# A change to a kernel

A Trainium2 kernel in Tile for eight cores. Each change is traced through the code before it is run; then its result is given, and at the end why.

## The inputs

From the reference program:

~~~python
D_MODEL = 2048
BATCH = 1
SEQ = 256
DEPTH = 1
CHUNK = 64
EPS = 1e-6
MIX_WIDTH = D_MODEL
RET_HEAD_DIM = 128
RET_WIDTH = MIX_WIDTH // 2
RET_HEADS = RET_WIDTH // RET_HEAD_DIM
ROPE_BASE = 10000.0
SWA_HEAD_DIM = 64
SWA_WIDTH = MIX_WIDTH - RET_WIDTH
SWA_HEADS = SWA_WIDTH // SWA_HEAD_DIM
SWA_GQA_RATIO = 8
SWA_KV_HEADS = SWA_HEADS // SWA_GQA_RATIO
SWA_WINDOW = 128
WINDOW_CHUNKS = SWA_WINDOW // CHUNK
RET_COLS = 4 * RET_WIDTH
SWA_Q_COLS = SWA_HEADS * SWA_HEAD_DIM
SWA_KV_COLS = SWA_KV_HEADS * SWA_HEAD_DIM
SWA_COLS = SWA_Q_COLS + 2 * SWA_KV_COLS
IN_COLS = RET_COLS + SWA_COLS
D_FF = ((8 * D_MODEL // 3 + 255) // 256) * 256
CONV_WIDTH = 3
NEG_INF = -1e30
kernel_name = "hybrid_retention_swa_sink_convglu"
_drawn_inputs = setup_float32
def setup_float32(seed: int = 0) -> dict:
    key = jax.random.key(0)
    ks = jax.random.split(key, 13)
    f32 = jnp.float32
    nrm = lambda k, shape: jax.random.normal(k, shape, f32)
    return {
        "x": nrm(ks[0], (BATCH, SEQ, D_MODEL)),
        "ln1": 1.0 + 0.02 * nrm(ks[1], (DEPTH, D_MODEL)),
        "w_in": nrm(ks[2], (DEPTH, D_MODEL, IN_COLS)) * D_MODEL ** -0.5,
        "b_swa": 0.02 * nrm(ks[3], (DEPTH, SWA_COLS)),
        "ret_gn": 1.0 + 0.02 * nrm(ks[4], (DEPTH, RET_WIDTH)),
        "sinks": nrm(ks[5], (DEPTH, SWA_HEADS)),
        "w_out": nrm(ks[6], (DEPTH, MIX_WIDTH, D_MODEL)) * MIX_WIDTH ** -0.5,
        "ln2": 1.0 + 0.02 * nrm(ks[7], (DEPTH, D_MODEL)),
        "w_ffn_in": nrm(ks[8], (DEPTH, D_MODEL, 2 * D_FF)) * D_MODEL ** -0.5,
        "conv_w": nrm(ks[9], (DEPTH, CONV_WIDTH, D_FF)) * CONV_WIDTH ** -0.5,
        "conv_b": 0.02 * nrm(ks[10], (DEPTH, D_FF)),
        "w_ffn_out": nrm(ks[11], (DEPTH, D_FF, D_MODEL)) * D_FF ** -0.5,
        "ln_f": 1.0 + 0.02 * nrm(ks[12], (D_MODEL,)),
    }
def setup_float32(seed=0):
    import zlib
    import numpy as np
    out = dict(_drawn_inputs(seed))
    spreads = {}
    factors = {'ln1': 2.961,
     'b_swa': 12.85,
     'ret_gn': 6.66,
     'sinks': 64.0,
     'ln2': 10.507,
     'conv_b': 14.99,
     'ln_f': 8.467}
    for name, (base, spread) in spreads.items():
        noise = np.random.default_rng([zlib.crc32(name.encode()), seed]).standard_normal(out[name].shape)
        drawn = base * np.exp(spread * noise) if base else spread * noise
        out[name] = __import__('jax').numpy.asarray(drawn.astype(out[name].dtype))
    for name, factor in factors.items():
        out[name] = (out[name] * factor).astype(out[name].dtype)
    return out
def setup_inputs():
    return {k: jnp.asarray(v).astype(jnp.bfloat16) for k, v in setup_float32(0).items()}
~~~

## The kernel

This version passes the check below. Lines that stand in the diff are not repeated here, as marked.

~~~python
import contextlib
import ml_dtypes
import numpy as np
import concourse.bass as bass
from concourse import mybir
from concourse.kernels.custom_comms.operand import DstId, remote_transfer
from concourse.libnrt import PhysicalAddress, get_dma_mask_from_physical, logical_to_physical_core_id
ACT = mybir.ActivationFunctionType
ALU = mybir.AluOpType
AXX = mybir.AxisListType.X
BF = mybir.dt.bfloat16
F32 = mybir.dt.float32
R8 = ("core_a", "core_b", "hbm")
C8 = ("hbm", "core_a", "core_b")
EPS = 1e-6
D = 2048
KT = 16
KI = 8
FS = 704
NB = 6
def col_block(r):
    return (r % 2) * 4 + r // 2
def input_shard_spec():
    return {
        "x": (None, None, "hbm"),
        "w_in": (None, "hbm", None),
        "ln1": (None, "hbm"),
        "ret_gn": (None, R8),
        "sinks": (None, R8),
        "w_out": (None, None, C8),
        "ln2": (None, C8),
        "conv_w": (None, None, R8),
        "conv_b": (None, R8),
        "w_ffn_out": (None, None, C8),
        "ln_f": (C8,),
    }
def _tables():
    half = 64
    inv = 10000.0 ** (-np.arange(half, dtype=np.float64) / half)
    ang = np.arange(256, dtype=np.float64)[:, None] * inv[None, :]
    cs = np.stack([np.cos(ang), np.sin(ang)], axis=1)
    cs = cs.reshape(2, 128, 2, 64).transpose(1, 0, 2, 3).reshape(128, 256).astype(np.float32)
    lg = np.log1p(-np.exp2(-5.0 - np.arange(8, dtype=np.float64)))
    i = np.arange(128)
    dist = np.abs(i[:, None] - i[None, :])
    ok = (i[:, None] // 64) <= (i[None, :] // 64)
    sc = 128.0 ** -0.5
    diag = np.exp(lg[:, None, None] * dist) * ok * sc
    off = np.exp(lg[:, None, None] * (128 + i[None, None, :] - i[None, :, None])) * sc
    dec = np.concatenate([off, diag], axis=2).astype(np.float32)
    dec = dec.reshape(8 * 128, 256)
    ident = np.eye(128, dtype=np.float32)
    im = np.zeros((128, 640), np.float32)
    im[0, :64] = 1
    im[1, 64:128] = 1
    NEG = -1e30
    im[0, 128 + 192 : 128 + 256] = NEG
    im[0, 384 + 192 : 384 + 256] = NEG
    im[1, 384 + 64 : 384 + 128] = NEG
    return cs, dec, ident, im
def kernel(tc, ins, outs):
    nc = tc.nc
    cs_np, dec_np, id_np, im_np = _tables()
    bf = lambda a: a.astype(ml_dtypes.bfloat16)
    tf_d = nc.inline_tensor(np.concatenate([cs_np, id_np], axis=1), name="tf_tab")
    id_d = nc.inline_tensor(bf(id_np), name="id_tab")
    im_d = nc.inline_tensor(bf(im_np), name="im_tab")
    dec_d = nc.inline_tensor(bf(dec_np), name="dec_tab")
    x = ins["x"]
    w_in = ins["w_in"]
    pid_sp = nc.sync.partition_id()
    pid_e = nc.tensor.partition_id()
    POOL = mybir.EngineType.Pool
    SYNC = mybir.DependencyInfo(mybir.DependencyClass.Sync, mybir.DependencyReason.DATA)
    with contextlib.ExitStack() as es:
        wp = es.enter_context(tc.sbuf_pool(name="weights", bufs=1))
# ... lines 77 to 87 stand in the diff
        vec = cp.tile([64, 128], BF, name="vec")
        nc.sync.dma_start(out=xn[0][:], in_=x[0, 0:128, :])
# ... lines 90 to 112 stand in the diff
        cs = tf[:, 0:256].rearrange("p (h a c) -> p h a c", h=2, a=2)
        idf = tf[:, 256:384]
        dec = cp.tile([128, 256], BF, name="dec")
        later(dec[:], dec_d[bass.ds(pid_sp * 128, 128), :])
        im_t = cp.tile([128, 640], BF, name="im")
        im = im_t[:]
        later(im, im_d[:, :])
        bsw = cp.tile([128, 256], BF, name="bsw")
        kvh = pid_sp // 4
        later(bsw[:, 0:128], ins["b_swa"][0, bass.ds(pid_sp * 128, 128)].partition_broadcast(128))
        for a in range(2):
            later(bsw[:, 128 + 64 * a : 192 + 64 * a], ins["b_swa"][0, bass.ds(kvh * 64 + (1024 + 128 * a), 64)].partition_broadcast(128))
        gnb = cp.tile([128, 128], BF, name="gnb")
        later(gnb[:], ins["ret_gn"][0, :].partition_broadcast(128))
        snk = cp.tile([128, 2], BF, name="snk")
        later(snk[:], ins["sinks"][0, :].partition_broadcast(128))
        n_tables = len(queue)
        wo = wp.tile([128, KT, 256], BF, name="wo")
# ... lines 131 to 141 stand in the diff
            for k0 in range(0, 16, 4):
# ... lines 143 to 150 stand in the diff
        nc.vector.memset(ones_b[:], 1.0)
        ones_f = cp.tile([128, 128], F32, name="ones_f")
        nc.vector.memset(ones_f[:], 1.0)
        nhalf = cp.tile([128, 2], F32, name="nhalf")
        nc.vector.memset(nhalf[:], -0.5)
        def rsqrt_into(out, ms):
            return nc.gpsimd.tensor_tensor(out=out, in0=ms, in1=nhalf[:, 0 : ms.shape[1]], op=ALU.pow)
        ssqr = sp.tile([128, 2], F32, name="ssqr")
        prec = [sp.tile([128, 768], BF, name=f"prec{h}") for h in range(2)]
        mixall = [sp.tile([128, 8, 2, 128], BF, name=f"mixall{h}") for h in range(2)]
        hall = [sp.tile([128, 8, 2, 128], BF, name=f"hall{h}") for h in range(2)]
        sqall = [sp.tile([128, 8], F32, name=f"sqall{h}") for h in range(2)]
        gall = [[sp.tile([128, 8, 2, 128], BF, name=f"gall{h}{i}") for i in range(3)] for h in range(2)]
# ... lines 164 to 171 stand in the diff
            node = arm.logical - arm.logical % 8
            pa = PhysicalAddress.from_phys(logical_to_physical_core_id(node + rank, 0, trn_type="TRN2"))
            return pa, get_dma_mask_from_physical(arm.pa.phys, pa.phys)
        def to_partner(dst, src, sem):
            for arm in tc.SwitchCoreId([POOL], n=128):
                pa, mask = core_of(arm, arm.logical % 8 ^ 1)
                nq = bin(mask).count("1")
                cc.remote_dma_fused(
                    [remote_transfer(dst_ids=[DstId(rid=pa.rid, pnc=pa.pnc)], dma_engine_mask=mask, remote_sem=cc.sems[sem].sem, src=src, dst=dst)]
                )
            cc.wait_inc(cc.sems[sem], nq, acquire=[dst])
        def allgather(dst, src, sem):
            n = cc.remote_dma_broadcast_einops(dst, src, remote_sem=cc.sems[sem], repeat="R p f -> S p R f")
            cc.wait_inc(cc.sems[sem], n, acquire=[dst])
        ssq = sp.tile([128, 2], F32, name="ssq")
        xT = []
        for h in range(2):
# ... lines 189 to 208 stand in the diff
        issue(n_tables)
        for h in range(2):
            c = sp.tile([128, 2, 64], F32, name=f"csr{h}")
# ... lines 212 to 228 stand in the diff
            last = k == KI - 1
            nc.tensor.matmul(PO[h][:], lhsT=lt, rhs=win[:, k, 0:4, bass.ds(oth, 128)], start=st, stop=last)
            nc.tensor.matmul(P2[h][:, 256:384], lhsT=lt, rhs=win[:, k, 4, bass.ds(oth, 128)], start=st, stop=last, **sk)
            kv = win[:, k, 5, :].rearrange("p (a c) -> p a c", a=2)
            nc.tensor.matmul(P2[h][:, 128:256], lhsT=lt, rhs=kv[:, :, bass.ds(kvc, 64)], start=False, stop=False, **sk)
            nc.tensor.matmul(P2[h][:, 0:128], lhsT=lt, rhs=win[:, k, 4, bass.ds(own, 128)], start=False, stop=False, **sk)
# ... lines 235 to 241 stand in the diff
            sk = dict(skip_group_check=True)
            nc.tensor.matmul(P1[h][:].rearrange("p g c -> p (g c)"), lhsT=idb, rhs=prec[h][:, 0:512], start=False, stop=True, **sk)
            nc.tensor.matmul(P2[h][:, 0:128], lhsT=idb, rhs=prec[h][:, 640:768], start=False, stop=False, **sk)
            nc.tensor.matmul(P2[h][:, 128:256], lhsT=idb, rhs=prec[h][:, 512:640], start=False, stop=True, **sk)
# ... lines 246 to 255 stand in the diff
            A = tp.tile([128, 2, 2, 64], F32, tag="rA", name=f"rA{h}")
            B = tp.tile([128, 2, 2, 64], F32, tag="rB", name=f"rB{h}")
            f4 = lambda t: t[:].rearrange("p a b c -> p (a b) c")
            nc.vector.tensor_tensor(out=f4(A), in0=qk, in1=csr[h][:, 0, :].unsqueeze(1).to_broadcast([128, 4, 64]), op=ALU.mult)
            nc.vector.tensor_tensor(out=f4(B), in0=qk, in1=csr[h][:, 1, :].unsqueeze(1).to_broadcast([128, 4, 64]), op=ALU.mult)
            rot = tp.tile([128, 2, 2, 64], BF, tag="rot", name=f"rot{h}")
            nc.vector.tensor_tensor(out=rot[:, :, 0, :], in0=A[:, :, 0, :], in1=B[:, :, 1, :], op=ALU.subtract)
            nc.gpsimd.tensor_tensor(out=rot[:, :, 1, :], in0=A[:, :, 1, :], in1=B[:, :, 0, :], op=ALU.add)
            v = sp.tile([128, 128], BF, name=f"vN{h}")
            nc.scalar.activation(v[:], P[:, 256:384], ACT.Copy, scale=rs1[h])
            vN.append(v)
# ... lines 267 to 280 stand in the diff
            pt = tp.tile([128, 2, 128], BF, tag="rpt", name=f"rpt{h}")
            j0 = 1 - h
            nc.vector.tensor_tensor(out=pt[:, j0:, :], in0=sps[:, j0:, :], in1=dec[:].rearrange("p (a b) -> p a b", a=2)[:, j0:, :], op=ALU.mult)
            yield
            gg = tp.tile([128, 128], F32, tag="gg", name=f"gg{h}")
# ... lines 286 to 292 stand in the diff
            st = tp.tile([128, 6], F32, tag="bnst", name=f"bnst{h}")
            nc.vector.bn_stats(st[:], ops[:])
            mv = tp.tile([128, 2], F32, tag="bnmv", name=f"bnmv{h}")
            nc.vector.bn_aggr(mv[:], st[:])
            ve = tp.tile([128, 1], F32, tag="bnve", name=f"bnve{h}")
            nc.vector.tensor_scalar(out=ve[:], in0=mv[:, 1:2], scalar1=EPS, scalar2=None, op0=ALU.add)
            rg = tp.tile([128, 1], F32, tag="bnrg", name=f"bnrg{h}")
            rsqrt_into(rg[:], ve[:])
            oc = tp.tile([128, 128], F32, tag="oc", name=f"oc{h}")
            nc.vector.scalar_tensor_tensor(out=oc[:], in0=ops[:], scalar=mv[:, 0:1], in1=sg[:], op0=ALU.subtract, op1=ALU.mult)
# ... lines 303 to 311 stand in the diff
            s = sp.tile([128, 5, 64], BF, name=f"sw{h}")
            sv = s[:].rearrange("p a b -> p (a b)")
            nc.vector.scalar_tensor_tensor(out=sv[:, 0:128], in0=P[:, 0:128], scalar=rs1[h], in1=bsw[:, 0:128], op0=ALU.mult, op1=ALU.add)
            nc.vector.scalar_tensor_tensor(out=sv[:, 192:320], in0=P[:, 128:256], scalar=rs1[h], in1=bsw[:, 128:256], op0=ALU.mult, op1=ALU.add)
# ... lines 316 to 322 stand in the diff
            nc.vector.tensor_copy(qz[0:64, 0, :], tps[0:64, 0, :])
            nc.vector.tensor_copy(qz[64:128, 1, :], tps[64:128, 0, :])
            kk = sp.tile([128, 128], BF, name=f"skT{h}")
            nc.scalar.copy(kk[:], tps[:, 1, :])
            kT_s.append(kk)
# ... lines 328 to 334 stand in the diff
                    nc.tensor.matmul(sps[:, hd, 64:128], lhsT=qz[:, hd, :], rhs=kT_s[0][:, 64:128], start=False, stop=False, skip_group_check=True)
                nc.tensor.matmul(sps[:, hd, 128:256], lhsT=qz[:, hd, :], rhs=kk[:], start=False, stop=True, skip_group_check=True)
            m0 = tp.tile([128, 2], F32, tag="m0", name=f"m0{h}")
            nc.vector.reduce_max(m0[:], sps[:, :, c0:256], axis=AXX)
            nm = tp.tile([128, 2], F32, tag="nm", name=f"nm{h}")
            nc.vector.scalar_tensor_tensor(out=nm[:], in0=m0[:], scalar=-0.125, in1=nsnk[:], op0=ALU.mult, op1=ALU.min)
            es_ = tp.tile([128, 2], F32, tag="es", name=f"es{h}")
            nc.gpsimd.tensor_tensor(out=es_[:], in0=nm[:], in1=snkf[:], op=ALU.add)
            yield
            den = tp.tile([128, 2], F32, tag="den", name=f"den{h}")
            p = p_sb[h]
            pc = 0 if h == 0 else 64
            for hd in range(2):
                nc.scalar.activation(p[:, hd, pc:], sps[:, hd, c0:256], ACT.Exp, bias=nm[:, hd : hd + 1], scale=0.125, accum_out=den[:, hd : hd + 1])
            ex = tp.tile([128, 2], F32, tag="ex", name=f"ex{h}")
            nc.scalar.activation(ex[:], es_[:], ACT.Exp)
            dn = tp.tile([128, 2], F32, tag="dn", name=f"dn{h}")
            nc.vector.tensor_tensor(out=dn[:], in0=den[:], in1=ex[:], op=ALU.add)
# ... lines 353 to 359 stand in the diff
                    nc.tensor.transpose(pps[:, hd, b, :], p[:, hd, 128 * b : 128 * b + 128], idb)
                if hd == 0:
                    nc.vector.tensor_copy(pT[:, hd], pps[:, hd])
# ... lines 363 to 385 stand in the diff
                project(1, k - LAG)
        send(0)
# ... lines 388 to 447 stand in the diff
            ss = tp.tile([128, 1], F32, tag="ss2", name=f"ss2{h}")
            nc.vector.reduce_sum(ss[:], sqall[h][:], axis=AXX)
            ms = tp.tile([128, 1], F32, tag="ms2", name=f"ms2{h}")
            nc.vector.tensor_scalar(out=ms[:], in0=ss[:], scalar1=1.0 / D, scalar2=EPS, op0=ALU.mult, op1=ALU.add)
            r = tp.tile([128, 1], F32, tag="r2", name=f"r2{h}")
# ... lines 453 to 459 stand in the diff
            rs2b.append(b)
        gT = [sp.tile([128, NB, 128], BF, name=f"gT{h}") for h in range(2)]
        aS = [sp.tile([128, NB, 130], BF, name=f"aS{h}") for h in range(2)]
        nc.vector.memset(aS[0][:, :, 0:2], 0.0)
# ... lines 464 to 472 stand in the diff
                        nc.tensor.matmul(ps[:, ab, :], lhsT=wf[:, kof[i], ab, 128 * b : 128 * b + 128], rhs=hall[h][:, i // 2, i % 2, :], start=i == 0, stop=i == KT - 1)
                pa, pbb = ps[:, 0, :], ps[:, 1, :]
            else:
                for i in range(KT):
                    nc.tensor.matmul(ps[:, 0, :], lhsT=wl[:, kof[i]].rearrange("p a c -> p (a c)"), rhs=hall[h][:, i // 2, i % 2, :], start=i == 0, stop=i == KT - 1)
                pa, pbb = ps[0:64, 0, :], ps[64:128, 0, :]
            if b == 0:
                norm2(h)
            rb = rs2b[h][:] if b < 5 else rs2b[h][64:128, :]
            a = aS[h]
            nc.vector.tensor_tensor(out=a[0:w, b, 2:130], in0=pa, in1=rs2b[h][0:w, :], op=ALU.mult)
            if h:
                nc.vector.tensor_copy(a[0:w, b, 0:2], aS[0][0:w, b, 128:130])
            bs = tp.tile([128, 128], BF, tag="bs", bufs=4, name=f"bs{h}{b}")
            nc.vector.tensor_tensor(out=bs[0:w, :], in0=pbb, in1=rb, op=ALU.mult)
            y = tp.tile([128, 128], F32, tag="cy", bufs=3, name=f"cy{h}{b}")
            cw = lambda j: vt[0:w, 2 + 6 * j + b : 3 + 6 * j + b]
            nc.vector.tensor_scalar(out=y[0:w, :], in0=a[0:w, b, 0:128], scalar1=cw(0), scalar2=cw(3), op0=ALU.mult, op1=ALU.add)
            y1 = tp.tile([128, 128], F32, tag="cy1", bufs=3, name=f"cy1{h}{b}")
            nc.vector.scalar_tensor_tensor(out=y1[0:w, :], in0=a[0:w, b, 1:129], scalar=cw(1), in1=y[0:w, :], op0=ALU.mult, op1=ALU.add)
            y2 = tp.tile([128, 128], F32, tag="cy2", bufs=3, name=f"cy2{h}{b}")
            nc.vector.scalar_tensor_tensor(out=y2[0:w, :], in0=a[0:w, b, 2:130], scalar=cw(2), in1=y1[0:w, :], op0=ALU.mult, op1=ALU.add)
            ge = tp.tile([128, 128], BF, tag="ge", bufs=4, name=f"ge{h}{b}")
            nc.scalar.activation(ge[0:w, :], y2[0:w, :], ACT.Gelu)
            nc.vector.tensor_tensor(out=gT[h][0:w, b, :], in0=ge[0:w, :], in1=bs[0:w, :], op=ALU.mult)
            if b % 2:
                i = b // 2
                allgather(gall[h][i][:].rearrange("p r a b -> p r (a b)"), gT[h][:, b - 1 : b + 1, :].rearrange("p a b -> p (a b)"), [6, 7, 8][i] + 3 * h)
        gh = [sp.tile([128, 4, 128], BF, name=f"gh{h}") for h in range(2)]
        def ffn_out(h):
# ... lines 503 to 509 stand in the diff
                    nc.tensor.matmul(ps[:], lhsT=gall[h][b // 2][:, r, b % 2, :], rhs=wu[:, r, b, :], start=False, stop=False)
            for m in range(4):
                nc.tensor.matmul(ps[:], lhsT=gh[h][:, m, :], rhs=wuh[:, m, :], start=False, stop=m == 3)
            z = sp.tile([128, 256], BF, name=f"z{h}")
            zs = sp.tile([128, 1], F32, name=f"zs{h}")
            jk = tp.tile([128, 256], BF, tag="jk", name=f"jk{h}")
            nc.scalar.activation(jk[:], ps[:], ACT.Square, accum_out=zs[:])
            nc.vector.tensor_tensor(out=z[:], in0=ps[:], in1=lnf[:], op=ALU.mult)
            total = {}
            for r in range(8):
                src_pa, dst_pa = (PhysicalAddress.from_phys(logical_to_physical_core_id(q, 0, trn_type="TRN2")) for q in (r, 0))
                total[r] = bin(get_dma_mask_from_physical(src_pa.phys, dst_pa.phys)).count("1")
            n = 2 * sum(total.values())
            for arm in tc.SwitchCoreId([POOL], n=128):
                me = arm.logical % 8
                pa, mask = core_of(arm, 0)
                sem = cc.sems[15 + h].sem
                for src, dst in ((z[:], fin[h][:, me, :]), (zs[:], finq[h][:, me : me + 1])):
                    cc.remote_dma_fused([remote_transfer(dst_ids=[DstId(rid=pa.rid, pnc=pa.pnc)], dma_engine_mask=mask, remote_sem=sem, src=src, dst=dst)])
                if me:
                    for _ in range(n // 16):
                        cc.remote_dma_fused([remote_transfer(dst_ids=[DstId(rid=arm.pa.rid, pnc=arm.pa.pnc)], dma_engine_mask=0xFFFF, remote_sem=sem)])
            cc.wait_inc(cc.sems[15 + h], n, acquire=[fin[h][:], finq[h][:]])
        def final(h):
            zq = tp.tile([128, 1], F32, tag="zq", name=f"zq{h}")
            nc.vector.reduce_sum(zq[:], finq[h][:], axis=AXX)
            zm = tp.tile([128, 1], F32, tag="zm", name=f"zm{h}")
            nc.vector.tensor_scalar(out=zm[:], in0=zq[:], scalar1=1.0 / D, scalar2=EPS, op0=ALU.mult, op1=ALU.add)
            zr = tp.tile([128, 1], F32, tag="zr", name=f"zr{h}")
            rsqrt_into(zr[:], zm[:])
            yo = sp.tile([128, 2, 4, 256], BF, name=f"yo{h}")
            for r in range(8):
                c = col_block(r)
                dst = yo[:, c // 4, c % 4, :]
                if r % 2:
                    nc.scalar.activation(dst, fin[h][:, r, 0:256], ACT.Copy, scale=zr[:])
                else:
                    nc.vector.tensor_scalar(out=dst, in0=fin[h][:, r, 0:256], scalar1=zr[:], scalar2=None, op0=ALU.mult)
            for q in range(2):
                eng = nc.scalar if q else nc.sync
                eng.dma_start(out=outs[0][0, 128 * h : 128 * h + 128, 1024 * q : 1024 * q + 1024], in_=yo[:, q].rearrange("p a b -> p (a b)"))
        ffn_in(0, 0)
        ffn_in(0, 1)
        ffn_in(1, 0)
        ffn_in(0, 2)
        ffn_in(1, 1)
        ffn_in(0, 3)
        ffn_in(1, 2)
        for k0 in range(0, 16, 4):
            nc.vector.tensor_copy(wl[:, k0 : k0 + 4], wf[:, k0 : k0 + 4, :, 640:704])
        ffn_in(0, 4)
        ffn_in(0, 5)
        ffn_in(1, 3)
        ffn_in(1, 4)
        ffn_in(1, 5)
        ffn_out(0)
        ffn_out(1)
        final(0)
        final(1)
~~~

## The check

Each version is built for the chip and then run in the instruction-level simulator with its race detector on. The run must end, and the outputs must be finite and agree with the reference within bounds. A version can fail by a data race, a semaphore race, a deadlock, NaN or inf, wrong values, a read of memory that it has not written, or a refusal by the build. The simulator fills memory that was never written with NaN and refuses most reads of bytes that still belong to an earlier tile. Tile gives a tile its slot at its first write; tiles of one tag take their slots in the order in which the code first writes them, while other ready work may be reordered; a deadlock over slots is found when the kernel is built.

## Change 1, to the kernel above

~~~diff
--- before.py
+++ after.py
@@ -77,11 +77,10 @@
         cp = es.enter_context(tc.sbuf_pool(name="consts", bufs=1))
         sp = es.enter_context(tc.sbuf_pool(name="acts", bufs=1))
         tp = es.enter_context(tc.sbuf_pool(name="tmp", bufs=2))
-        pp = es.enter_context(tc.psum_pool(name="ps", bufs=4))
-        def pm(shape, dt, name):
-            return pp.tile(shape, dt, tag="m", name=name)
-        def pb(shape, dt, name):
-            return pp.tile(shape, dt, tag="p", name=name)
+        pp = es.enter_context(tc.psum_pool(name="ps", bufs=1))
+        es.enter_context(tc.manual_schedule(engines={mybir.EngineType.PE, mybir.EngineType.SP, POOL}))
+        def bank(i, shape, dt, name):
+            return pp.tile(shape, dt, tag=f"bank{i}", name=name)
         xn = [sp.tile([128, 1024], BF, name=f"xn{h}") for h in range(2)]
         idb_t = cp.tile([128, 128], BF, name="idb")
         idb = idb_t[:]
@@ -90,23 +89,24 @@
         nc.scalar.dma_start(out=xn[1][:], in_=x[0, 128:256, :])
         nc.sync.dma_start(out=idb, in_=id_d[:, :])
         nc.scalar.dma_start(out=vec[0:8, :], in_=ins["ln1"][0, :].rearrange("(k p) -> k p", p=128))
-        nc.gpsimd.memset(vec[32:64, :], 0.0)
+        nc.vector.memset(vec[32:64, :], 0.0)
         win = wp.tile([128, KI, 6, 256], BF, tag="big", name="win")
         pair = pid_sp // 2
         wsrc = w_in[0, :, 0:5120].rearrange("(k p) (g m c) -> k p g m c", p=128, m=4, c=256)
         for k in range(KI):
+            if k % 2 == 0:
+                nc.sync.dma_start(out=win[:, k : k + 2, 5, :], in_=w_in[0, 128 * k : 128 * k + 256, 5120:5376].rearrange("(k p) c -> p k c", p=128))
             nc.sync.dma_start(out=win[:, k, 0:5, :], in_=wsrc[k, :, :, bass.ds(pair, 1), :].rearrange("p g m c -> p (g m) c"))
-            if k % 2:
-                nc.sync.dma_start(out=win[:, k - 1 : k + 1, 5, :], in_=w_in[0, 128 * k - 128 : 128 * k + 128, 5120:5376].rearrange("(k p) c -> p k c", p=128))
         queue = []
         def later(dst, src):
             queue.append((dst, src))
-        gate = [None]
+        gate = []
         def issue(n):
             for dst, src in queue[:n]:
                 d = nc.sync.dma_start(out=dst, in_=src)
-                if gate[0] is not None:
-                    tc.add_manual_dep(d.ins, gate[0].ins.name, SYNC, reason="load after an exchange")
+                for g in gate:
+                    tc.add_manual_dep(d.ins, g.ins.name, SYNC, reason="load after an exchange")
+                gate.clear()
             del queue[:n]
         tf = cp.tile([128, 384], F32, name="tf")
         later(tf[:], tf_d[:, :])
@@ -131,11 +131,11 @@
         for k0 in range(0, 16, 4):
             later(wo[:, k0 : k0 + 4, :], ins["w_out"][0, 128 * k0 : 128 * k0 + 512, :].rearrange("(k p) c -> p k c", p=128))
         later(vec[32:34, :], ins["ln2"][0, :].rearrange("(k p) -> k p", p=128))
-        for j in range(4):
-            src = ins["conv_w"][0, j, :] if j < 3 else ins["conv_b"][0, :]
-            r = 34 + 6 * j
-            later(vec[r : r + 5, :], src[0:640].rearrange("(k p) -> k p", p=128))
-            later(vec[r + 5 : r + 6, 0:64], src[640:704].unsqueeze(0))
+        cw6 = vec[34:52, :].rearrange("(j k) c -> j k c", k=6)
+        later(cw6[:, 0:5, :], ins["conv_w"][0, :, 0:640].rearrange("j (k p) -> j k p", p=128))
+        later(cw6[:, 5, 0:64], ins["conv_w"][0, :, 640:704])
+        later(vec[52:57, :], ins["conv_b"][0, 0:640].rearrange("(k p) -> k p", p=128))
+        later(vec[57:58, 0:64], ins["conv_b"][0, 640:704].unsqueeze(0))
         n_out = len(queue) - n_tables
         wf = wp.tile([128, KT, 2, FS], BF, name="wf")
         for c0, c1 in ((0, 256), (256, 512), (512, 704)):
@@ -143,8 +143,10 @@
                 for ab in range(2):
                     src = ins["w_ffn_in"][0, 128 * k0 : 128 * k0 + 512, bass.ds(pid_sp * FS + (5632 * ab + c0), c1 - c0)]
                     later(wf[:, k0 : k0 + 4, ab, c0:c1], src.rearrange("(k p) c -> p k c", p=128))
+        lnf = cp.tile([128, 256], BF, name="lnf")
+        later(lnf[:], ins["ln_f"][:].partition_broadcast(128))
         vt0 = cp.tile([128, 8], F32, name="vt0")
-        vps = pm([128, 8], BF, "vps")
+        vps = bank(6, [128, 8], BF, "vps")
         nc.tensor.transpose(vps[:], vec[0:8, :], idb[0:8, 0:8])
         nc.vector.tensor_copy(vt0[:], vps[:])
         ones_b = cp.tile([128, 1], BF, name="ones_b")
@@ -164,8 +166,8 @@
         fin = [sp.tile([128, 8, 256], BF, name=f"fin{h}") for h in range(2)]
         finq = [sp.tile([128, 8], F32, name=f"finq{h}") for h in range(2)]
         for h in range(2):
-            nc.gpsimd.memset(fin[h][:], 0.0)
-            nc.gpsimd.memset(finq[h][:], 0.0)
+            nc.vector.memset(fin[h][:], 0.0)
+            nc.vector.memset(finq[h][:], 0.0)
         shared = [ssqr, *prec, *mixall, *hall, *sqall, *gall[0], *gall[1], *fin, *finq]
         cc = es.enter_context(tc.collective(replica_groups=[list(range(8))], shared_outs=[t[:] for t in shared], sems=17))
         def core_of(arm, rank):
@@ -189,20 +191,20 @@
             junk = tp.tile([128, 1024], BF, tag="junk", name=f"junk{h}")
             nc.scalar.activation(junk[:], xn[h][:], ACT.Square, accum_out=ssq[:, h : h + 1])
             t = sp.tile([128, KI, 128], BF, name=f"xT{h}")
-            ps = pm([128, KI, 128], BF, f"xtp{h}")
+            ps = bank(7 - h, [128, KI, 128], BF, f"xtp{h}")
             for k in range(KI):
                 nc.tensor.transpose(ps[:, k, :], xn[h][:, 128 * k : 128 * k + 128], idb)
             nc.vector.tensor_tensor(out=t[:], in0=ps[:], in1=vt0[:].unsqueeze(2).to_broadcast([128, KI, 128]), op=ALU.mult)
             xT.append(t)
         to_partner(ssqr[:], ssq[:], 12)
         ss1 = sp.tile([128, 2], F32, name="ss1")
-        nc.gpsimd.tensor_tensor(out=ss1[:], in0=ssq[:], in1=ssqr[:], op=ALU.add)
+        nc.vector.tensor_tensor(out=ss1[:], in0=ssq[:], in1=ssqr[:], op=ALU.add)
         ms1 = sp.tile([128, 2], F32, name="ms1")
-        nc.gpsimd.tensor_scalar(out=ms1[:], in0=ss1[:], scalar1=1.0 / D, scalar2=EPS, op0=ALU.mult, op1=ALU.add)
+        nc.vector.tensor_scalar(out=ms1[:], in0=ss1[:], scalar1=1.0 / D, scalar2=EPS, op0=ALU.mult, op1=ALU.add)
         rsq1 = sp.tile([128, 2], F32, name="rsq1")
         rsqrt_into(rsq1[:], ms1[:])
         rsq1h = sp.tile([128, 2], F32, name="rsq1h")
-        nc.gpsimd.tensor_scalar(out=rsq1h[:], in0=rsq1[:], scalar1=0.5, scalar2=None, op0=ALU.mult)
+        nc.vector.tensor_scalar(out=rsq1h[:], in0=rsq1[:], scalar1=0.5, scalar2=None, op0=ALU.mult)
         rs1 = [rsq1[:, h : h + 1] for h in range(2)]
         rs1h = [rsq1h[:, h : h + 1] for h in range(2)]
         csr = []
@@ -212,17 +214,17 @@
             nc.gpsimd.tensor_scalar(out=c[:], in0=cs[:, h], scalar1=rs1[h], scalar2=None, op0=ALU.mult)
             csr.append(c)
         snkf = cp.tile([128, 2], F32, name="snkf")
-        nc.gpsimd.tensor_copy(snkf[:], snk[:])
+        nc.vector.tensor_copy(snkf[:], snk[:])
         nsnk = cp.tile([128, 2], F32, name="nsnk")
-        nc.gpsimd.tensor_scalar(out=nsnk[:], in0=snk[:], scalar1=-1.0, scalar2=None, op0=ALU.mult)
+        nc.vector.tensor_scalar(out=nsnk[:], in0=snk[:], scalar1=-1.0, scalar2=None, op0=ALU.mult)
         own = (pid_e % 2) * 128
         oth = 128 - own
         kvc = (pid_e // 4) * 64
         P1, P2, PO = [], [], []
         for h in range(2):
-            P1.append(pb([128, 4, 128], F32, f"P1_{h}"))
-            PO.append((pb if h == 0 else pm)([128, 4, 128], F32, f"PO_{h}"))
-            P2.append((pb if h == 0 else pm)([128, 512], F32, f"P2_{h}"))
+            PO.append(bank(3 * h, [128, 4, 128], F32, f"PO_{h}"))
+            P2.append(bank(3 * h + 1, [128, 512], F32, f"P2_{h}"))
+            P1.append(bank(3 * h + 2, [128, 4, 128], F32, f"P1_{h}"))
         def project(h, k):
             st, sk = k == 0, dict(skip_group_check=True)
             lt = xT[h][:, k, :]
@@ -235,7 +237,7 @@
             nc.tensor.matmul(P1[h][:], lhsT=lt, rhs=win[:, k, 0:4, bass.ds(own, 128)], start=st, stop=False, **sk)
         def send(h):
             t = sp.tile([128, 768], BF, name=f"psend{h}")
-            gate[0] = nc.scalar.copy(t[:, 0:512], PO[h][:].rearrange("p g c -> p (g c)"))
+            gate.append(nc.scalar.copy(t[:, 0:512], PO[h][:].rearrange("p g c -> p (g c)")))
             nc.vector.tensor_copy(t[:, 512:768], P2[h][:, 128:384])
             to_partner(prec[h][:], t[:], 13 + h)
         def accumulate(h):
@@ -246,10 +248,10 @@
         vN, kT_r, kT_s, sw = [], [], [], []
         mixT = [sp.tile([128, 2, 128], BF, name=f"mixT{h}") for h in range(2)]
         p_sb = [sp.tile([128, 2, 128 + 128 * h], BF, name=f"p_sb{h}") for h in range(2)]
-        nc.gpsimd.memset(p_sb[1][:], 0.0)
+        nc.vector.memset(p_sb[1][:], 0.0)
         qzs = [sp.tile([128, 2, 128], BF, name=f"qz{h}") for h in range(2)]
         for h in range(2):
-            nc.gpsimd.memset(qzs[h][:], 0.0)
+            nc.vector.memset(qzs[h][:], 0.0)
         def retention(h):
             P = P1[h][:].rearrange("p g c -> p (g c)")
             qk = P[:, 0:256].rearrange("p (a b c) -> p (a b) c", a=2, b=2)
@@ -267,14 +269,14 @@
             th = tp.tile([128, 128], F32, tag="th", name=f"th{h}")
             nc.scalar.activation(th[:], P[:, 384:512], ACT.Tanh, scale=rs1h[h])
             yield
-            tps = pm([128, 2, 128], BF, f"rtp{h}")
+            tps = bank((6, 3)[h], [128, 2, 128], BF, f"rtp{h}")
             for a in range(2):
                 nc.tensor.transpose(tps[:, a, :], rot[:, a].rearrange("p b c -> p (b c)"), idb)
             qkT = sp.tile([128, 2, 128], BF, name=f"qkT{h}")
             nc.scalar.copy(qkT[:], tps[:])
             kT_r.append(qkT)
             yield
-            sps = pm([128, 2, 128], F32, f"rs{h}")
+            sps = bank((7, 2)[h], [128, 2, 128], F32, f"rs{h}")
             for s in range(h + 1):
                 j = s + 1 - h
                 nc.tensor.matmul(sps[:, j, :], lhsT=kT_r[s][:, 1, :], rhs=qkT[:, 0, :], start=True, stop=True)
@@ -286,7 +288,7 @@
             nc.vector.scalar_tensor_tensor(out=gg[:], in0=P[:, 384:512], scalar=rs1h[h], in1=gnb[:], op0=ALU.mult, op1=ALU.mult)
             sg = tp.tile([128, 128], F32, tag="sg", name=f"sg{h}")
             nc.vector.scalar_tensor_tensor(out=sg[:], in0=th[:], scalar=1.0, in1=gg[:], op0=ALU.add, op1=ALU.mult)
-            ops = pm([128, 128], F32, f"ro{h}")
+            ops = bank((6, 3)[h], [128, 128], F32, f"ro{h}")
             for s in range(h + 1):
                 nc.tensor.matmul(ops[:], lhsT=pt[:, s + 1 - h, :], rhs=vN[s][:], start=s == 0, stop=s == h)
             yield
@@ -303,9 +305,9 @@
             yield
             ro = tp.tile([128, 128], BF, tag="ro", name=f"rout{h}")
             nc.vector.tensor_scalar(out=ro[:], in0=oc[:], scalar1=rg[:], scalar2=None, op0=ALU.mult)
-            tp2 = pm([128, 128], BF, f"rot2{h}")
+            tp2 = bank((7, 2)[h], [128, 128], BF, f"rot2{h}")
             nc.tensor.transpose(tp2[:], ro[:], idb)
-            gate[0] = nc.scalar.copy(mixT[h][:, 0, :], tp2[:])
+            gate.append(nc.scalar.copy(mixT[h][:, 0, :], tp2[:]))
             yield
         def swa(h):
             P = P2[h]
@@ -316,7 +318,7 @@
             nc.gpsimd.tensor_copy(sv[:, 128:192], sv[:, 192:256])
             sw.append(s)
             yield
-            tps = pm([128, 2, 128], BF, f"stp{h}")
+            tps = bank((0, 4)[h], [128, 2, 128], BF, f"stp{h}")
             nc.tensor.transpose(tps[:, 0, :], sv[:, 0:128], idb)
             nc.tensor.transpose(tps[:, 1, :], sv[:, 128:256], idb)
             qz = qzs[h]
@@ -328,7 +330,7 @@
             yield
             nk = 128 if h == 0 else 192
             c0 = 256 - nk
-            sps = pm([128, 2, 256], F32, f"ss{h}")
+            sps = bank((1, 0)[h], [128, 2, 256], F32, f"ss{h}")
             for hd in range(2):
                 nc.tensor.matmul(sps[:, hd, c0:256], lhsT=im[:, 0:128], rhs=im[:, 128 + 256 * h + c0 : 128 + 256 * h + 256], start=True, stop=False, skip_group_check=True)
                 if h:
@@ -353,7 +355,7 @@
             rd = tp.tile([128, 2], F32, tag="rd", name=f"rd{h}")
             nc.vector.reciprocal(rd[:], dn[:])
             nb = h + 1
-            pps = pm([128, 2, nb, 128], BF, f"ppt{h}")
+            pps = bank((0, 4)[h], [128, 2, nb, 128], BF, f"ppt{h}")
             pT = tp.tile([128, 2, nb, 128], BF, tag="pT", name=f"pT{h}")
             for hd in range(2):
                 for b in range(nb):
@@ -363,23 +365,22 @@
                 else:
                     nc.scalar.copy(pT[:, hd], pps[:, hd])
             yield
-            ops = pm([128, 2, 64], F32, f"so{h}")
+            ops = bank((1, 0)[h], [128, 2, 64], F32, f"so{h}")
             for hd in range(2):
                 for b in range(nb):
                     nc.tensor.matmul(ops[:, hd, :], lhsT=pT[:, hd, b, :], rhs=sw[b + h + 1 - nb][:, 4, :], start=b == 0, stop=b == nb - 1)
             so = tp.tile([128, 2, 64], BF, tag="so", name=f"sout{h}")
             nc.vector.tensor_tensor(out=so[:], in0=ops[:], in1=rd[:].unsqueeze(2).to_broadcast([128, 2, 64]), op=ALU.mult)
-            tp2 = pm([128, 128], BF, f"sot{h}")
+            tp2 = bank((6, 4)[h], [128, 128], BF, f"sot{h}")
             nc.tensor.transpose(tp2[:], so[:].rearrange("p a b -> p (a b)"), idb)
-            nc.vector.tensor_copy(mixT[h][:, 1, :], tp2[:])
+            gate.append(nc.vector.tensor_copy(mixT[h][:, 1, :], tp2[:]))
             yield
         def attention(h):
-            gens = [retention(h), swa(h)]
-            while gens:
-                gens = [g for g in gens if next(g, g) is not g]
+            for _ in zip(retention(h), swa(h), strict=False):
+                yield
         def mix_exchange(h):
             allgather(mixall[h][:].rearrange("p r a b -> p r (a b)"), mixT[h][:].rearrange("p a b -> p (a b)"), h)
-        LAG = 3
+        LAG = 5
         for k in range(KI):
             project(0, k)
             if k >= LAG:
@@ -388,60 +389,67 @@
         issue(2)
         for k in range(KI - LAG, KI):
             project(1, k)
-        accumulate(0)
+            if k == KI - 2:
+                accumulate(0)
         send(1)
         issue(n_out - 2 + 2)
-        attention(0)
+        ga, gb = attention(0), attention(1)
+        for _ in range(2):
+            next(ga)
         accumulate(1)
+        for _ in range(3):
+            next(ga)
+            next(gb)
+        next(ga, None)
+        gate.clear()
         mix_exchange(0)
-        attention(1)
+        for _ in gb:
+            pass
         mix_exchange(1)
         issue(2)
         vt = cp.tile([128, 32], F32, name="vt")
-        vp2 = pm([128, 64], BF, "vp2")
+        vp2 = bank(6, [128, 64], BF, "vp2")
         nc.tensor.transpose(vp2[:, 0:32], vec[32:64, :], idb[32:64, 32:64])
         nc.vector.tensor_copy(vt[:], vp2[:, 0:32])
         xcol = (pid_e // 2) * 256
         x1l = [sp.tile([128, 2, 128], BF, name=f"x1l{h}") for h in range(2)]
         x1n = [sp.tile([128, 256], BF, name=f"x1n{h}") for h in range(2)]
         def out_proj(h):
-            ps = pb([128, 2, 128], F32, f"op{h}")
+            ps = bank((7, 1)[h], [128, 2, 128], F32, f"op{h}")
             for cb in range(2):
                 nc.tensor.matmul(ps[:, cb, :], lhsT=xn[h][:, bass.ds(xcol + 128 * cb, 128)], rhs=idb, start=True, stop=False)
                 for r in range(8):
                     for j in range(2):
                         nc.tensor.matmul(ps[:, cb, :], lhsT=wo[:, 8 * j + r, 128 * cb : 128 * cb + 128], rhs=mixall[h][:, r, j, :], start=False, stop=(r == 7 and j == 1))
             nc.vector.tensor_scalar(out=x1l[h][:, 0, :], in0=ps[:, 0, :], scalar1=vt[:, 0:1], scalar2=None, op0=ALU.mult)
-            gate[0] = nc.scalar.activation(x1l[h][:, 1, :], ps[:, 1, :], ACT.Copy, scale=vt[:, 1:2])
+            gate.append(nc.scalar.activation(x1l[h][:, 1, :], ps[:, 1, :], ACT.Copy, scale=vt[:, 1:2]))
             allgather(hall[h][:].rearrange("p r a b -> p r (a b)"), x1l[h][:].rearrange("p a b -> p (a b)"), 2 + h)
             sq = tp.tile([128, 2, 128], BF, tag="x1sq", name=f"x1sq{h}")
             nc.scalar.activation(sq[:], ps[:], ACT.Square)
             x1b = tp.tile([128, 2, 128], BF, tag="x1b", name=f"x1b{h}")
             nc.vector.tensor_copy(x1b[:], ps[:])
-            qs = pm([128, 1], F32, f"qs{h}")
+            qs = bank((6, 0)[h], [128, 1], F32, f"qs{h}")
             for cb in range(2):
                 nc.tensor.matmul(qs[:], lhsT=sq[:, cb, :], rhs=ones_b[:], start=cb == 0, stop=cb == 1)
             qf = tp.tile([128, 1], F32, tag="qf", name=f"qf{h}")
-            nc.vector.tensor_copy(qf[:], qs[:])
+            gate.append(nc.vector.tensor_copy(qf[:], qs[:]))
             n = cc.remote_dma_broadcast_einops(sqall[h][:].unsqueeze(2), qf[:], remote_sem=cc.sems[4 + h], repeat="R p f -> S p R f")
             cc.wait_inc(cc.sems[4 + h], n, acquire=[sqall[h][:]])
-            xt = pm([128, 2, 128], BF, f"x1t{h}")
+            xt = bank((6, 0)[h], [128, 2, 128], BF, f"x1t{h}")
             for cb in range(2):
                 nc.tensor.transpose(xt[:, cb, :], x1b[:, cb, :], idb)
             nc.vector.tensor_copy(x1n[h][:], xt[:].rearrange("p a b -> p (a b)"))
-        out_proj(0)
-        issue(3)
-        out_proj(1)
-        issue(len(queue))
         wu = wp.tile([128, 8, 5, 256], BF, tag="big", name="wu")
         wuh = wp.tile([128, 4, 256], BF, name="wuh")
         for r in range(8):
-            nc.sync.dma_start(out=wu[:, r], in_=ins["w_ffn_out"][0, FS * r : FS * r + 640, :].rearrange("(b p) c -> p b c", p=128))
+            later(wu[:, r], ins["w_ffn_out"][0, FS * r : FS * r + 640, :].rearrange("(b p) c -> p b c", p=128))
         for q in range(2):
             src = ins["w_ffn_out"][0, :, :].rearrange("(m q f) c -> q f m c", q=2, f=FS)
-            nc.sync.dma_start(out=wuh[64 * q : 64 * q + 64], in_=src[q, 640:704])
-        lnf = cp.tile([128, 256], BF, name="lnf")
-        nc.sync.dma_start(out=lnf[:], in_=ins["ln_f"][:].partition_broadcast(128))
+            later(wuh[64 * q : 64 * q + 64], src[q, 640:704])
+        out_proj(0)
+        issue(2)
+        out_proj(1)
+        issue(len(queue))
         wl = wp.tile([128, KT, 2, 64], BF, name="wl")
         rs2b = []
         def norm2(h):
@@ -453,7 +461,7 @@
             rsqrt_into(r[:], ms[:])
             dg = tp.tile([128, 128], F32, tag="dg", name=f"dg{h}")
             nc.vector.tensor_scalar(out=dg[:], in0=idf, scalar1=r[:], scalar2=None, op0=ALU.mult)
-            ps = pb([128, 128], F32, f"rsb{h}")
+            ps = bank((6, 0)[h], [128, 128], F32, f"rsb{h}")
             nc.tensor.matmul(ps[:], lhsT=ones_f[:], rhs=dg[:], start=True, stop=True)
             b = sp.tile([128, 128], F32, name=f"rs2b{h}")
             nc.vector.tensor_copy(b[:], ps[:])
@@ -464,9 +472,11 @@
         for h in range(2):
             nc.vector.memset(gT[h][64:128, 5, :], 0.0)
         kof = [2 * col_block(r) + j for r in range(8) for j in range(2)]
+        unit = [0]
         def ffn_in(h, b):
             w = 128 if b < 5 else 64
-            ps = pm([128, 2, 128], F32, f"u{h}{b}")
+            ps = bank(2 + unit[0] % 4, [128, 2, 128], F32, f"u{h}{b}")
+            unit[0] += 1
             if b < 5:
                 for ab in range(2):
                     for i in range(KT):
@@ -503,7 +513,7 @@
             g5 = gall[h][2][0:64, :, 1, :].rearrange("p (m q) t -> p m q t", q=2)
             nc.vector.tensor_copy(gh[h][0:64], g5[:, :, 0, :])
             nc.vector.tensor_copy(gh[h][64:128], g5[:, :, 1, :])
-            ps = pb([128, 256], F32, f"y{h}")
+            ps = bank((7, 1)[h], [128, 256], F32, f"y{h}")
             nc.tensor.matmul(ps[:], lhsT=idb, rhs=x1n[h][:], start=True, stop=False)
             for b in range(5):
                 for r in range(8):
~~~

### Trace

1. Hunks in order.
   - Pools: tags "m" and "p" (`bufs=4` each) become `bank0` to `bank7` with `bufs=1`. PE, SP and Pool come under `manual_schedule`.
   - `vec` memset moves to Vector. Column group 5 of `win` is loaded before groups 0:5. `gate` becomes a list, cleared after the first load of an `issue`.
   - The conv loads go from eight to four, two of them through `cw6`. `lnf`, `wu` and `wuh` join `queue`.
   - Memsets of `fin`, `finq`, `p_sb` and `qzs`, and the `ss1`/`ms1`/`rsq1h`/`snkf`/`nsnk` operations, move to Vector.
   - PO, P2 and P1 take banks 0-2 for h=0 and 3-5 for h=1. Attention, `out_proj`, `norm2` and `ffn_out` tiles get fixed banks; `ffn_in` rotates over banks 2-5.
   - `attention` becomes a generator over `zip`. LAG goes from 3 to 5. `accumulate(0)` moves before `project(1, 7)`, and `attention(0)` and `attention(1)` are interleaved.

2. Does `zip(retention(h), swa(h), strict=False)` lose the tail of a generator? Retention yields after `th`, `qkT`, `pt`, `ops`, before `ro`, and at its end: six. `swa` yields after `sw.append`, after `kT_s.append`, after `es_`, after `pT`, and at its end: five. Pulls 1 to 5 advance both. Pull 6 runs retention through `gate.append(nc.scalar.copy(mixT[h][:, 0, :], tp2[:]))`, and only then does `swa` stop. `ga` gets 2 + 3 + `next(ga, None)` = 6 pulls; `gb` gets 3, then `for _ in gb` runs 4, 5 and the tail. Both halves of `mixT` are written before each `mix_exchange`.

3. List reads under interleaving: the order is ga1, ga2, accumulate(1), ga3, gb1, ga4, gb2, ga5, gb3, ga6, gb4, gb5, gb6. `vN[0]` and `sw[0]` are appended in ga1, `kT_r[0]` and `kT_s[0]` in ga2. Their h=1 users start at gb3, so every index names the intended tile.

4. One slot per bank and PE in program order: can a first write wait for a reader that comes later? The sequences follow, without the `ffn_in` tiles of banks 2 to 4.
   - Bank 0: PO_0 (read by `send(0)`), stp0 (ga2), ppt0 (ga4, read in ga4), ss1 (gb3, last read by the Exp in gb4), so1 (gb5), qs1, x1t1, rsb1.
   - Bank 1: P2_0 (last read `sv` in ga1), ss0 (ga3, last read ga4), so0 (ga5), op1, y1.
   - Bank 2: P1_0 is still read by `gg` in ga4; rs1 comes in gb3, later. Then rot21 in gb6.
   - Bank 3: PO_1 (read by `send(1)`), rtp1 (gb2), ro1 (gb4).
   - Bank 4: P2_1 (read gb1), stp1 (gb2), ppt1 (gb4), sot1 (gb5).
   - Bank 5: P1_1, last read by `gg` in gb4, then only `ffn_in` tiles.

5. Bank 6 is tightest: vps, xtp1, rtp0 (ga2), ro0 (ga4), sot0 (ga5). Pull 5 runs retention before `swa`, so `bn_stats` and the `oc` operation that read ro0 are emitted ahead of the sot0 transpose. Neither needs a later PE instruction. Then vp2, qs0, x1t0, rsb0. Bank 7: xtp0, rs0 (ga3, read by `pt`), rot20 (ga6), op0, y0. No reader stands behind its successor.

6. `ffn_in` makes 12 units on banks `2 + unit[0] % 4`: the first is 2, unit 4 returns to 2, unit 11 is bank 5. In a `b == 0` unit, `norm2(h)` puts a matmul into bank 6 or 0 while `ps` lives in 2-5. That matmul waits for `dg`, hence the Pool `rsqrt_into`, and Pool has already passed the `sqall` wait by then. No cycle. The largest shapes, `[128, 512]` F32 and `[128, 8, 128]` BF, are 2048 bytes, one bank.

7. PE reaches `accumulate(0)` after `project(1, 6)` and waits for `prec[0]`. The data of the partner's `send(0)` come only from its own PO_0 and P2_0, complete before that point. Pool waits run in the same order on each core (12, 13, 14, then 0, 1, and onward), and each send stands ahead of its own wait. No core waits for a later send of its peer.

8. Queue counts: `n_out` was 4 + 1 + 8 = 13 and is now 4 + 1 + 2 + 2 = 9. `issue(2)` takes two; `issue(n_out - 2 + 2)` takes nine: seven from this group, including all of `vec`, plus two of `wf`. `vp2` is emitted after that. `wu` reuses tag "big" and is issued in the last `issue`, after all `win` matmuls. `lnf` follows `wf` and is issued before `ffn_out`. Of the loads on SP, each gate instruction on Vector or Scalar needs only earlier ones, so SP does not block itself.

9. `win`: at even k the load covers rows 128k to 128k+255 into `win[:, k : k + 2, 5, :]`; k = 0, 2, 4, 6 fill all eight.

10. Moved operations: Vector reads and writes SBUF, and each pair of inputs starts at partition 0. `pow` stays on Pool. `fin` and `finq` are still cleared before `tc.collective(... shared_outs ...)` is entered, and remote writes come after several exchanges.

11. `cw6 = vec[34:52, :].rearrange("(j k) c -> j k c", k=6)`. Row 34 + 6j + k is what `vt[0:w, 2 + 6 * j + b ...]` expects; `conv_b` at 52:58 is j = 3. The index map is right. But `cw6[:, 0:5, :]` has steps of 6 partitions, 1 partition and 1 element, so a non-leading dimension of an SBUF destination steps partitions. The Trainium skill's DMA page says such a pattern builds and runs but, on the chip, takes the partition from dim 0 alone and applies later steps inside the row. By that rule, in the group of j = 0, rows 35 to 38 would stay at the memset's zero and four 256-byte blocks would run past `vec`. `cw6[:, 5, 0:64]` steps partitions only in dim 0.

12. Is step 11 a failure of this check? The check compares simulated values, and the page's measurement is of silicon. Read as a plain tensor view, the pattern names exactly the right 15 rows. No printed line closes this doubt, and it stays the main one; a chip-like reading would give wrong convolution taps.

13. Weighing: slot order, generator tails, exchange order, queue counts and gates all close by counted lines. The riskiest new access is `later(cw6[:, 0:5, :], ...)`; its tensor indices agree with `cw`, but the chip's addressing rule goes against it. The forecast is a narrow pass in the simulator, with wrong values as the likeliest alternative.

Verdict before the run: it passes the check (chance of passing: 60 in 100).

### Result

The version read memory that it had not written, or went out of bounds.

~~~text
concourse.bass_interp.WorkerFailure: Worker process crashed during simulation: 1 (exit code 1), 2 (exit code 1), 3 (exit code 1), 4 (exit code 1), 7 (exit code 1), 8 (exit code 1)
Worker 1 raised ValueError: vec_118: access pattern [[768, 3], [1, 640]] at element offset 4352, with 2-byte elements, spans bytes [0, 1280) of each partition, counted from the tensor's first byte there, but the tensor's bytes there are [0, 256). On trn2 a run past the end does not wrap into the next partition: it lands on whatever is allocated after the tensor in the same one. Keep the access inside the tensor, or allocate one tensor that covers the whole range
(The other workers' errors are in this exception's `raised`, and on stderr.)
~~~

## Trying a fix

Step 11 found it: element offset 4352 is row 34 times 128, `[768, 3]` is the six-row step, and `[1, 640]` is five rows of 128 merged, hence 1280 bytes against 256. One load per `j` puts the five partitions in dim 0; `cw6[:, 5, 0:64]` already complies.

~~~diff
--- before.py
+++ after.py
@@ -133,5 +133,6 @@
         later(vec[32:34, :], ins["ln2"][0, :].rearrange("(k p) -> k p", p=128))
         cw6 = vec[34:52, :].rearrange("(j k) c -> j k c", k=6)
-        later(cw6[:, 0:5, :], ins["conv_w"][0, :, 0:640].rearrange("j (k p) -> j k p", p=128))
+        for j in range(3):
+            later(vec[34 + 6 * j : 39 + 6 * j, :], ins["conv_w"][0, j, 0:640].rearrange("(k p) -> k p", p=128))
         later(cw6[:, 5, 0:64], ins["conv_w"][0, :, 640:704])
         later(vec[52:57, :], ins["conv_b"][0, 0:640].rearrange("(k p) -> k p", p=128))
~~~

Each load now writes 256 bytes in each of five consecutive partitions, so nothing runs past `vec`. `n_out` rises from 9 to 11 and is counted from the queue, so the second issue still covers all of `vec` plus two `wf` loads. The tail load keeps a six-partition step in dim 0, which the rule allows. The remaining risk is a race or a deadlock of the exchanges elsewhere in this large change that the early crash hid; steps 4 to 8 speak against it. Chance of passing: 77 in 100.

The patched version passed the check.

The run confirms that one load per `j` cures the fault and that nothing else in the change fails this check; the patched version was not run on a chip. It gives up the merged load: the conv loads are six, not four. No hunk was tested alone. The forecast's "the second issue" is the third call, `issue(n_out - 2 + 2)`, after `issue(n_tables)` and `issue(2)`.

## Why change 1 failed

The message reports the overrun, and the Trainium skill's DMA page gives the rule behind it: only dim 0 of an SBUF-side pattern chooses the partition. Before the change, each `later(vec[r : r + 5, :], ...)` had its partitions in dim 0. On a chip, by that page, rows 35 to 38 and their like in the other two groups would miss their taps, and 1024 bytes per run would land on whatever follows `vec`.

The trace in hindsight. Steps 12 and 13 went wrong in the weighing. Step 11 had the line, the rule and the four 256-byte blocks past `vec`. Step 12 set against them "Read as a plain tensor view, the pattern names exactly the right 15 rows", which is true of the flat indices but does not show that the simulator addresses flatly; it left the doubt open, and step 13 still forecast a pass. Step 13's fallback of wrong values missed that the overrun itself is refused first.

Step 7 calls the waits of the exchanges "Pool waits" and step 6 says "Pool has already passed the `sqall` wait". `cc.wait_inc` as printed, without `block_collective=True`, holds no engine; later accesses to the `acquire` buffers wait. For step 6 the reader held is `nc.vector.reduce_sum(ss[:], sqall[h][:], axis=AXX)` on Vector. That no cycle follows still stands, as `qf` and its sends precede that read, and the patched version passed the check.

To carry over. When a DMA reads or writes SBUF through a rearranged view, write out the pattern with dim 0 as the only partition step and compare the bytes that the remaining dims reach, counted from the start of the tensor's row, with the tensor's bytes in one partition. A reach past them is an access out of bounds, even if the flat indices name the right rows; the page exempts only a destination walked through a DGE shape register.
